# A change to a kernel

A Trainium2 kernel in raw Bass. Each change is traced through the code before it is run; then its result is given, and at the end why.

## The inputs

From the reference program:

~~~python
D_MODEL = 1024
BATCH = 1
SEQ = 256
DEPTH = 2
GRID_W = 64
CTX_LEN = 256
N_MIXERS = 2
N_ATTN_LAYERS = (DEPTH + 1) // 2
N_LRU_LAYERS = DEPTH // 2
HEAD_DIM = 64
N_HEADS = 16
N_KV_HEADS = 4
GROUP = N_HEADS // N_KV_HEADS
WINDOW = 128
ATTN_BLOCK = 128
ROPE_THETA = 10000.0
D_RNN = 1280
LRU_BLOCKS = 16
LRU_BLOCK_W = D_RNN // LRU_BLOCKS
CONV_W = 4
CONV_LEFT = 2
LRU_C = 8.0
N_EXPERTS = 64
TOP_K = 8
N_GROUPS = 8
TOPK_GROUPS = 4
D_EXPERT = 256
ROUTED_SCALE = 2.5
MOE_BLOCK = 128
RMS_EPS = 1e-6
kernel_name = 'hybrid_swa_sink_rglru_moe_dit'
~~~

The reference program's inputs, by name, type and shape:

~~~text
x: float32 [1, 256, 1024]
c: float32 [1, 1024]
ctx: float32 [1, 256, 1024]
c_ctx: float32 [1024]
ada_w: float32 [2, 1024, 6144]
ada_b: float32 [2, 6144]
norm1_g: float32 [2, 1024]
norm2_g: float32 [2, 1024]
attn_w_qkv: float32 [1, 1024, 1536]
attn_w_o: float32 [1, 1024, 1024]
attn_sink: float32 [1, 16]
lru_w_in: float32 [1, 1024, 2560]
lru_conv_w: float32 [1, 4, 1280]
lru_conv_b: float32 [1, 1280]
lru_wa: float32 [1, 2, 16, 80, 80]
lru_ba: float32 [1, 2, 1280]
lru_wx: float32 [1, 2, 16, 80, 80]
lru_bx: float32 [1, 2, 1280]
lru_lam: float32 [1, 2, 1280]
lru_w_out: float32 [1, 1280, 1024]
moe_router_w: float32 [2, 1024, 64]
moe_router_bias: float32 [2, 64]
moe_w_gate: float32 [2, 64, 1024, 256]
moe_w_up: float32 [2, 64, 1024, 256]
moe_w_down: float32 [2, 64, 256, 1024]
shared_w_gate: float32 [2, 1024, 256]
shared_w_up: float32 [2, 1024, 256]
shared_w_down: float32 [2, 256, 1024]
final_g: float32 [1024]
~~~

## The kernel

This version passes the check below. Parts that the changes do not touch are left out, as marked.

~~~python
import math
import concourse.bass as bass
from concourse import mybir
from contextlib import ExitStack
F32 = mybir.dt.float32
BF16 = mybir.dt.bfloat16
F32R = mybir.dt.float32r
I32 = mybir.dt.int32
U32 = mybir.dt.uint32
ALU = mybir.AluOpType
ACT = mybir.ActivationFunctionType
AX = mybir.AxisListType
P = 128
D = 1024
KD = D // P
SEQ = 256
CTX = 256
TOK = SEQ + CTX
LAT_TILES = SEQ // P
TILES = TOK // P
NMOD = 6
SH1, SC1, GATE1, SH2, SC2, GATE2 = range(NMOD)
EPS = 1e-6
GRID_W = 64
ROPE_THETA = 10000.0
HEADS = 16
KV = 4
GROUP = HEADS // KV
HD = 64
QD = HEADS * HD
# ... lines 31 to 33 left out
SCALE = HD ** -0.5
NEG = -1e30
RNN = 1280
# ... lines 37 to 42 left out
TOPK = 8
GROUPS = 8
PER_GROUP = EXPERTS // GROUPS
# ... lines 46 to 59 left out
FIELD = {}
# ... lines 61 to 65 left out
class Chain:
    def __init__(self, eng, sem):
        self.eng, self.sem, self.n = eng, sem, 0
# ... lines 69 to 74 left out
class Core:
    def __init__(self, nc, stack, ins, table, out):
        self.nc, self.stack, self.ins, self.out = nc, stack, ins, out
        self.table_dram = table
        self.mod_rows = nc.dram_tensor("mod_rows", (2, 2, NMOD * D), F32, kind="Internal").ap()
        self.h2_rows = nc.dram_tensor("h2_rows", (TOK, D), F32, kind="Internal").ap()
        self.y_rows = nc.dram_tensor("y_rows", (TOK * TOPK, D), F32, kind="Internal").ap()
        self.mod_layer = 0
        self.sems = []
    def sem(self, name):
        self.sems.append(self.nc.alloc_semaphore(name=name))
        return self.sems[-1]
# ... lines 87 to 92 left out
    def mod_slots(self, first, n):
        return self.mods[:, first:first + n, :] if first < 8 else self.mods_rest[:, first - 8:first - 8 + n, :]
    def mod(self, t, m):
        return self.mod_slots(MOD_SLOT[self.mod_layer][t // LAT_TILES][m], 1)[:, 0, :]
    def mod_source(self, layer, stream, a, b):
        rows = self.mod_rows[layer, stream, a * D:b * D]
        return rows.partition_broadcast(P).rearrange("p (m d) -> p m d", d=D)
# ... lines 100 to 186 stand in the diff
                dve.wait_ge(x_in, 48)
# ... lines 188 to 211 stand in the diff
        self.squared, self.rooted = g.sem(tag + "_squared"), g.sem(tag + "_rooted")
        self.steps, self.ready = g.sem(tag + "_steps"), g.sem(tag + "_ready")
    def act(self, act, t):
# ... lines 215 to 217 left out
        act.activation(g.root[:, t:t + 1], g.sumsq[:, t:t + 1], ACT.Sqrt, bias=g.eps[:, 0:1], scale=1.0 / D).then_inc(self.rooted, 1)
    def dve(self, dve, t):
        g, h = self.g, self.g.h[:, t, :]
        dve.wait_ge(self.rooted, t + 1)
        dve.reciprocal(g.rstd[:, t:t + 1], g.root[:, t:t + 1]).then_inc(self.steps, 1)
        dve.wait_ge(self.steps, 2 * t + 1 if self.shift else t + 1)
        rows = dve.scalar_tensor_tensor(h, g.x[:, t, :], g.rstd[:, t:t + 1], self.gain(t), ALU.mult, ALU.mult)
        if self.shift is None:
            rows.then_inc(self.ready, 1)
            return
        rows.then_inc(self.steps, 1)
        dve.wait_ge(self.steps, 2 * t + 2)
        dve.tensor_tensor(h, h, self.shift(t), ALU.add).then_inc(self.ready, 1)
def qkv_phase(g, qT, kT, v):
    nc, ins = g.nc, g.ins
    PAIRS = HEADS // 2
    CH = 256
    NCH = QKV // CH
    HALF_Q = QD // 2
    with ExitStack() as st:
        sb = lambda n, s, d=F32: st.enter_context(nc.sbuf_tensor(n, s, d))
        h_hi = sb("n1_h_hi", [P, KD, TOK], F32R)
        h_lo = sb("n1_h_lo", [P, KD, TOK], F32R)
        w_hi = sb("qkv_w_hi", [P, 2, KD, CH], F32R)
        w_lo = sb("qkv_w_lo", [P, 2, KD, CH], F32R)
# ... lines 243 to 248 stand in the diff
        w_first = [g.sem(f"qkv_w_first{m}") for m in range(WPARTS)]
        hturned, h_high, h_split, hi_s, lo_s = (g.sem("qkv_" + n) for n in ("hturned", "h_high", "h_split", "hi_s", "lo_s"))
# ... lines 251 to 254 left out
        BANKS = 3
        on_dve = lambda n: jobs[n][1] < LAT_TILES and jobs[n][0] < NCH - 1
# ... lines 257 to 262 stand in the diff
        with nc.Block() as block:
            @block.sync
            def _(sp):
                src = ins["attn_w_qkv"][0].rearrange("(p k) n -> p k n", k=KD)
                for n, (c, k0, k1) in enumerate(parts):
# ... lines 268 to 270 left out
                    if c < NCH - 2:
                        half, a = divmod(c, 2)
                        for s in range(2):
                            c0 = half * HALF_Q + s * (HALF_Q // 2) + a * (CH // 2)
                            sp.dma_start(w[:, c % 2, k0:k1, s * (CH // 2):(s + 1) * (CH // 2)],
                                         src[:, k0:k1, c0:c0 + CH // 2]).then_inc(done, 16)
                    else:
                        sp.dma_start(w[:, c % 2, k0:k1, :], src[:, k0:k1, c * CH:(c + 1) * CH]).then_inc(done, 16)
            def chunk_loaded(c):
                return 16 * sum((2 if b < NCH - 2 else 1) for b in range(1, c + 1) if b % 2 == c % 2)
            def turned_out(copy, m, done):
                kind, i = chunks[m]
                ps = g.ps[:, 6 + m % 2, :]
                if kind == "q":
                    copy(qT[:, i, :], ps).then_inc(done, 1)
                else:
                    copy(kT[0:HD, i, 0, :], ps[0:HD, :]).then_inc(done, 1)
# ... lines 288 to 323 left out
            def _(dve):
                chain = Chain(dve, chain_s)
                def rows_low(t):
                    for b in range(2):
                        dve.wait_ge(h_high, 2 * t + b + 1)
                        part = (slice(None), slice(4 * b, 4 * b + 4), slice(t * P, (t + 1) * P))
# ... lines 330 to 345 left out
                halves = lambda a: a.rearrange("p (h x s f) -> p h x s f", x=2, s=2, f=HD // 4)
                for n, (c, t) in enumerate(jobs):
# ... lines 348 to 352 left out
                    c0, s0 = (FIELD[f][0] + t * HD for f in ("rope_c", "rope_s"))
# ... lines 354 to 356 left out
                    chain.done(dve.tensor_tensor(heads(out), heads(ps), cos, ALU.mult))
                    for s in range(2):
                        last = chain.done(dve.tensor_tensor(halves(rot)[:, :, :, s, :], halves(ps)[:, :, :, 1 - s, :],
                                                            sin[:, None, :, s, :].to_broadcast([P, nh, 2, HD // 4]), ALU.mult))
# ... lines 361 to 366 stand in the diff
                    turned_out(dve.tensor_copy, m, turned_v)
# ... lines 368 to 373 stand in the diff
                    if t:
                        pe.wait_ge(h_split, 2 * t)
                    for k in range(KD):
                        last = pe.transpose(g.ps[:, k // 4, (k % 4) * P:(k % 4 + 1) * P], g.h[:, t, k::KD], g.ident)
                    last.then_inc(hturned, 1)
                turn_rows(0)
                for n, (c, t) in enumerate(jobs):
# ... lines 381 to 385 left out
                    for k in range(KD):
# ... lines 387 to 390 left out
                        tok = slice(t * P, (t + 1) * P)
                        for m, (h, wp) in enumerate(((h_hi, w_hi), (h_lo, w_hi), (h_hi, w_lo))):
                            cols = wp[:, c % 2, k, :]
                            if c < NCH - 2:
                                cols = cols.rearrange("p (s g d) -> p g s d", s=2, d=HD)
# ... lines 396 to 401 stand in the diff
                    if m >= 2:
                        pe.wait_ge(turned_a if m % 2 else turned_v, m // 2)
                    for t in range(TILES):
                        src = qk[:, t, (QD if kind == "k" else 0) + i * P:(QD if kind == "k" else 0) + (i + 1) * P]
                        last = pe.transpose(g.ps[:, 6 + m % 2, t * P:(t + 1) * P], src, g.ident)
                    last.then_inc(turned, 1)
def attention_phase(g, qT, kT, v, o):
    nc, ins = g.nc, g.ins
# ... lines 410 to 414 left out
    with ExitStack() as st:
        sb = lambda n, s, d=F32: st.enter_context(nc.sbuf_tensor(n, s, d))
# ... lines 417 to 427 left out
        HALF = HEADS // 2
        with nc.Block() as block:
            @block.sync
            def _(sp):
                sp.dma_start(sink[:], ins["attn_sink"][0].partition_broadcast(P)).then_inc(sink_in, 16)
# ... lines 433 to 479 left out
                def finish(n):
                    t, hs = n // 2, slice(n % 2 * HALF, (n % 2 + 1) * HALF)
                    dve.wait_ge(biased, HALF * (n + 1))
                    dve.tensor_tensor(sinkexp[:, t, hs], nbias[:, t, hs], sink[:, hs], ALU.add).then_inc(sink_arg, 1)
                    dve.wait_ge(sink_exp, n + 1)
                    dve.wait_ge(exped, HALF * (n + 1))
                    chain.link(dve.tensor_tensor(rowsum[:, t, hs], rowsum[:, t, hs], sinkexp[:, t, hs], ALU.add))
                    chain.link(dve.reciprocal(rowsum[:, t, hs], rowsum[:, t, hs]))
                    dve.wait_ge(mixed, HALF * (n + 1))
                    dve.tensor_tensor(o[:, t, n % 2 * 512:(n % 2 + 1) * 512].rearrange("p (h d) -> p h d", d=HD),
                                      g.ps[:, O_BANK + n % 2, :].rearrange("p (h d) -> p h d", d=HD),
                                      rowsum[:, t, hs, None].to_broadcast([P, HALF, HD]), ALU.mult).then_inc(o_evac, 1)
# ... lines 492 to 511 left out
            def _(act):
# ... lines 513 to 522 left out
                for u in range(len(units) + AHEAD):
                    if u < len(units):
# ... lines 525 to 530 left out
                        act.activation(prob[:, u % S_BANKS, k0:TOK], g.ps[:, u % S_BANKS, k0:TOK], ACT.Exp,
                                       bias=nbias[:, t, hd:hd + 1], scale=SCALE, accum_out=rowsum[:, t, hd:hd + 1]).then_inc(exped, 1)
                    if u >= LAG and (u - LAG) % 2 == 1 and u - LAG < len(units):
                        copy(u - LAG)
# ... lines 535 to 541 stand in the diff
        sb = lambda n, s, d=F32: st.enter_context(nc.sbuf_tensor(n, s, d))
# ... lines 543 to 549 stand in the diff
        w_ready = [g.sem(f"{tag}_w_ready{i}") for i in range(nk // WG)]
        turned, done, h_stored = g.sem(tag + "_turned"), g.sem(tag + "_done"), g.sem(tag + "_h_stored")
        hturned, hT_done = g.sem(tag + "_hturned"), g.sem(tag + "_hT_done")
        g.h_stored, g.h_stores = h_stored, tiles
        norm = NormRows(g, tag + "_n2", lambda t: g.mod(t, SH2), lambda t: g.mod(t, SC2))
# ... lines 555 to 568 stand in the diff
                    if rows > kp:
                        sp.wait_ge(padded[i % 2], i // 2 + 1)
                    sp.dma_start(w[0:kp, WG * i:WG * (i + 1), :], w_dram[:, WG * i:WG * (i + 1), :]).then_inc(w_ready[i], 16)
                for t in range(tiles):
                    sp.wait_ge(norm.ready, t + 1)
                    sp.dma_start(g.h2_rows[t * P:(t + 1) * P, :], g.h[:, t, :]).then_inc(h_stored, 16)
            @block.tensor
            def _(pe):
                def turn_rows(t):
                    pe.wait_ge(norm.ready, t + 1)
# ... lines 579 to 582 left out
                    last.then_inc(hturned, 1)
# ... lines 584 to 591 left out
                for t in range(tiles):
# ... lines 593 to 597 left out
                    for k in range(nk):
                        if t == 0 and k % WG == 0:
                            pe.wait_ge(w_ready[k // WG], 16)
                        for j in range(2):
# ... lines 602 to 607 stand in the diff
                turn_rows(tiles - 1)
            @block.scalar
            def _(act):
                for dst, stream, r0, r1 in late_mods:
                    act.dma_start(g.mod_slots(dst, r1 - r0), g.mod_source(g.mod_layer, stream, r0, r1)).then_inc(mod_in, 16)
                if src is not None:
# ... lines 614 to 617 left out
                def rows_turned(t):
                    act.wait_ge(hturned, t + 1)
# ... lines 620 to 622 left out
                for t in range(tiles):
                    act.wait_ge(added, t + 1)
# ... lines 625 to 630 left out
            def _(dve):
                if src is not None:
                    for t in range(tiles):
                        dve.wait_ge(turned, t + 1)
                        dve.tensor_copy(srcT[:, KD // 2:KD, t * P:(t + 1) * P],
                                        g.ps[:, 1, :].rearrange("p (k c) -> p k c", c=P)).then_inc(turned_v, 1)
                if rows > kp:
# ... lines 638 to 643 stand in the diff
                    dve.wait_ge(done, t + 1)
                    if t >= 2:
                        dve.wait_ge(added, t - 1)
                    y = g.ps[:, 4 + 2 * (t % 2):6 + 2 * (t % 2), :].rearrange("p a b -> p (a b)")
                    dve.tensor_tensor(gated[:, t % 2, :], y, g.mod(t, GATE1), ALU.mult).then_inc(gated_s, 1)
# ... lines 649 to 654 stand in the diff
        self.slot = sb(n + "slot", [P, tiles, EXPERTS])
        self.entry = sb(n + "entry", [P, tiles, EXPERTS, 3])
        self.expert = sb(n + "expert", [1, NBMAX], I32)
        self.count = sb(n + "count", [1, 1], I32)
class ExpertWeights:
    def __init__(self, g, sb, layer):
        ins, tag = g.ins, f"m{layer}_"
        self.wgu = sb(tag + "wgu", [P, 2, 2, KD, FE])
        self.wd = sb(tag + "wd", [P, 2, KF, D])
        self.wgu_in = [g.sem(f"{tag}wgu_in{q}") for q in range(2)]
        self.wd_in = [g.sem(f"{tag}wd_in{q}") for q in range(2)]
        self.gate_up_w = [ins[n][layer].rearrange("e (p k) f -> e p k f", k=KD) for n in ("moe_w_gate", "moe_w_up")]
        self.down_w = ins["moe_w_down"][layer].rearrange("e (p j) d -> e p j d", j=KF)
# ... lines 668 to 676 left out
class PairWeights:
    def __init__(self, g, sb, layer):
        ins, tag = g.ins, f"m{layer}_"
        self.wgu = sb(tag + "wgu", [P, 2, 2, KD, FE])
        self.wd = sb(tag + "wd", [P, 2, KF, D])
        self.gate_in, self.up_in, self.down_in = (g.sem(f"{tag}{n}_in") for n in ("gate", "up", "down"))
        self.gate_w, self.up_w = (ins[n][layer].rearrange("e (p k) f -> e p k f", k=KD) for n in ("moe_w_gate", "moe_w_up"))
        self.down_w = ins["moe_w_down"][layer].rearrange("e (p j) d -> e p j d", j=KF)
# ... lines 685 to 697 left out
def route_phase(g, layer, tiles, routes, weights):
    nc, ins = g.nc, g.ins
    tag = f"r{layer}"
    E, S = EXPERTS, slots_of(tiles)
    full = tiles * P // S
    with ExitStack() as st:
        sb = lambda n, s, d=F32: st.enter_context(nc.sbuf_tensor(f"{tag}_{n}", s, d))
        sem = lambda n: g.sem(f"{tag}_{n}")
# ... lines 706 to 713 left out
        gated = g.h[:, 2, :]
# ... lines 715 to 734 left out
        w_in, wgu_in, wd_in = sem("w_in"), sem("wgu_in"), sem("wd_in")
# ... lines 736 to 744 left out
            def _(sp):
                sp.dma_start(wr[:], ins["moe_router_w"][layer].rearrange("(p k) e -> p k e", k=KD)).then_inc(w_in, 16)
                sp.dma_start(rbias[:], ins["moe_router_bias"][layer].partition_broadcast(P)).then_inc(w_in, 16)
                sp.dma_start(wgu[:, 0, :, :], ins["shared_w_gate"][layer].rearrange("(p k) f -> p k f", k=KD)).then_inc(wgu_in, 16)
                sp.dma_start(wgu[:, 1, :, :], ins["shared_w_up"][layer].rearrange("(p k) f -> p k f", k=KD)).then_inc(wgu_in, 16)
                sp.dma_start(wd[:], ins["shared_w_down"][layer].rearrange("(p j) d -> p j d", j=KF)).then_inc(wd_in, 16)
                sp.wait_ge(g.h_stored, 16 * g.h_stores)
                weights.prefetch(sp)
# ... lines 753 to 807 left out
            def _(act):
                act.wait_ge(routed, 1)
                act.activation(score[:], g.ps[:, ROUTER, 0:tiles * E].rearrange("p (t e) -> p t e", e=E), ACT.Sigmoid).then_inc(scored, 1)
                for t in range(tiles):
                    act.wait_ge(gu_done, t + 1)
                    act.activation(act_g[:, t, :], g.ps[:, GU + t, 0:FE], ACT.Silu).then_inc(silued, 1)
                for t in range(tiles):
                    act.wait_ge(turned, t + 1)
                    if t >= 2:
                        act.wait_ge(y_done, t - 1)
                    act.activation(hidT[:, t % 2, :, :], g.ps[:, ROUTER, 0:FE].rearrange("p (j c) -> p j c", c=P), ACT.Copy).then_inc(hidT_s, 1)
# ... lines 819 to 906 left out
def expert_phase(g, layer, tiles, routes, weights):
    nc, ins = g.nc, g.ins
    tag = f"m{layer}"
    S = slots_of(tiles)
    last_token, last_row = tiles * P - 1, tiles * P * TOPK - 1
    with ExitStack() as st:
        sb = lambda n, s, d=F32: st.enter_context(nc.sbuf_tensor(f"{tag}_{n}", s, d))
        sem = lambda n: g.sem(f"{tag}_{n}")
# ... lines 915 to 1205 left out
def expert_pair_phase(g, layer, tiles, routes, weights):
    nc = g.nc
    tag = f"m{layer}"
    S = slots_of(tiles)
    last_token, last_row = tiles * P - 1, tiles * P * TOPK - 1
    half = (slice(0, S), slice(S, 2 * S))
    with ExitStack() as st:
        sb = lambda n, s, d=F32: st.enter_context(nc.sbuf_tensor(f"{tag}_{n}", s, d))
        sem = lambda n: g.sem(f"{tag}_{n}")
# ... lines 1215 to 1307 left out
                def project(i, a, loaded, done):
                    pe.wait_ge(loaded, 32 * i + 32)
                    pe.sem_inc(issue, 1)
                    for k in range(KD):
                        for s in range(2):
                            last = pe.matmul(g.ps[half[s], GU, a * FE:(a + 1) * FE], xT[:, k, half[s]], wgu[:, s, a, k, :],
                                             start=(k == 0), stop=(k == KD - 1))
                    last.then_inc(done, 1)
# ... lines 1316 to 1417 left out
def combine_phase(g, layer, tiles):
    nc = g.nc
    tag = f"c{layer}"
    H = D // 2
    jobs = [(t, h) for t in range(tiles) for h in range(2)]
    with ExitStack() as st:
        sb = lambda n, s, d=F32: st.enter_context(nc.sbuf_tensor(f"{tag}_{n}", s, d))
        rows = sb("rows", [P, 4, TOPK, H])
        total = sb("total", [P, 2, H])
        rows_in = [g.sem(f"{tag}_rows_in{q}") for q in range(4)]
        summed, pe_summed, scaled = g.sem(f"{tag}_summed"), g.sem(f"{tag}_pe_summed"), g.sem(f"{tag}_scaled")
        src = g.y_rows[0:tiles * P * TOPK, :].rearrange("(t p k) d -> t p k d", p=P, k=TOPK)
        added, mod_in, stored = g.sem(f"{tag}_added"), g.sem(f"{tag}_mod_in"), g.sem(f"{tag}_stored")
# ... lines 1431 to 1457 left out
            def _(pe):
                for t in range(tiles):
                    pe.wait_ge(rows_in[2 * (t % 2)], 16 * (t // 2 + 1))
                    if t >= 2:
                        pe.wait_ge(scaled, 2 * (t - 1))
                    for k in range(TOPK):
                        last = pe.matmul(g.ps[:, t % 2, :], g.ident, rows[:, 2 * (t % 2), k, :], start=(k == 0), stop=(k == TOPK - 1))
                    last.then_inc(pe_summed, 1)
            @block.scalar
            def _(act):
                for t in range(tiles):
                    act.wait_ge(added, 2 * (t + 1))
                    norm.act(act, t)
# ... lines 1471 to 1492 left out
BA, BX, LAM, CW, CB = 0, 2, 4, 6, 10
def lru_in_phase(g, par, uc, gate, hsum):
    nc, ins = g.nc, g.ins
    CH = 320
    CB_BLOCKS = CH // RW
# ... lines 1498 to 1500 left out
    with ExitStack() as st:
        sb = lambda n, s, d=F32: st.enter_context(nc.sbuf_tensor(n, s, d))
# ... lines 1503 to 1506 left out
        spare = g.mods[:].rearrange("p m d -> p (m d)")
# ... lines 1508 to 1512 left out
        w_ready = [g.sem(f"li_w_ready{q}") for q in range(2)]
        w_first = [g.sem(f"li_w_first{m}") for m in range(WPARTS)]
        hturned, h_high, h_split, hi_s, lo_s = (g.sem("li_" + n) for n in ("hturned", "h_high", "h_split", "hi_s", "lo_s"))
        par_in, par_turned, par_s = g.sem("li_par_in"), g.sem("li_par_turned"), g.sem("li_par_s")
        done, evac, turned, padded = g.sem("li_done"), g.sem("li_evac"), g.sem("li_turned"), g.sem("li_padded")
        padz, chain_s, conv, tap0 = g.sem("li_padz"), g.sem("li_chain"), g.sem("li_conv"), g.sem("li_tap0")
        order = list(range(RNN // CH, 2 * RNN // CH)) + list(range(RNN // CH))
        U = RNN // CH
# ... lines 1521 to 1531 left out
        with nc.Block() as block:
            @block.sync
            def _(sp):
                src = ins["lru_w_in"][0].rearrange("(p k) n -> p k n", k=KD)
                for n, (i, k0, k1) in enumerate(parts):
                    if i >= 2:
                        sp.wait_ge(lo_s, part_of(i - 2) + 1 if i > 2 else WPARTS)
                    sp.dma_start(w[:, i % 2, k0:k1, :], src[:, k0:k1, order[i] * CH:(order[i] + 1) * CH]).then_inc(
                        w_first[n] if i == 0 else w_ready[i % 2], 16)
            @block.gpsimd
            def _(pool):
                for i, name in enumerate(("lru_ba", "lru_bx", "lru_lam")):
                    pool.dma_start(praw[32 * i:32 * i + 32, 0, :], ins[name][0].rearrange("d (n c) -> (d n) c", c=RW)).then_inc(par_in, 16)
                pool.dma_start(praw[0:64, 1, :], ins["lru_conv_w"][0].rearrange("j (n c) -> (j n) c", c=RW)).then_inc(par_in, 16)
                pool.dma_start(praw[64:80, 1, :], ins["lru_conv_b"][0].rearrange("(n c) -> n c", c=RW)).then_inc(par_in, 16)
                pool.memset(upad, 0.0).then_inc(padz, 1)
                pool.wait_ge(padz, 1)
                pool.memset(uc[64:RP, :, :], 0.0).then_inc(padz, 1)
# ... lines 1550 to 1589 left out
            def _(act):
# ... lines 1591 to 1608 left out
                for n, (i, t) in enumerate(jobs):
# ... lines 1610 to 1618 left out
                    for m in blocks_after[n]:
# ... lines 1620 to 1625 left out
                        act.activation(uc[0:RW, m, :].rearrange("p (s c) -> p s c", s=2), upad[:, q, :, 0:SEQ], ACT.Identity,
                                       bias=col(CB, m), scale=col(CW, m)).then_inc(tap0, 1)
            @block.vector
            def _(dve):
                chain = Chain(dve, chain_s)
                def rows_low(t):
                    for b in range(2):
                        dve.wait_ge(h_high, 2 * t + b + 1)
                        part = (slice(None), slice(4 * b, 4 * b + 4), slice(t * P, (t + 1) * P))
# ... lines 1635 to 1664 left out
def lru_scan_phase(g, par, uc, gate, hsum):
    nc, ins = g.nc, g.ins
    IG = 4
    blocks = [(d, ch) for d in range(2) for ch in range(RB)]
# ... lines 1669 to 1675 stand in the diff
        wa = sb("wa", [RP, 2 * RB, RW])
# ... lines 1677 to 1679 left out
        r = g.mods[0:RW, :, :].rearrange("p m d -> p (m d)").rearrange("p (n c) -> p n c", c=TOK)[:, 0:SLOTS, :]
# ... lines 1681 to 1685 left out
        back = g.h[0:RW, 3, 2 * CTX:D].rearrange("p (b c) -> p b c", c=SEQ)
        w_in, wa_padded = [sem("w_in0"), sem("w_in1")], sem("wa_padded")
        w_done, zs, ln_s, chain_s = sem("w_done"), sem("zs"), sem("ln_s"), sem("chain")
# ... lines 1689 to 1694 stand in the diff
                for d in range(2):
                    for dst, name, zeroed in ((wa, "lru_wa", wa_padded), (wx, "lru_wx", padded)):
# ... lines 1697 to 1702 stand in the diff
                    if ch == 0:
                        pe.wait_ge(w_in[d], 32)
                    if j >= GB:
                        pe.wait_ge(sig, 2 * (j - GB + 1))
# ... lines 1707 to 1713 stand in the diff
                            c0 = (n % 2) * SEQ + t * P
                            last = pe.transpose(g.ps[0:RW, m, c0:c0 + P], gate[:, t, n * RW:(n + 1) * RW], g.ident)
                    last.then_inc(gturned, 1)
            @block.scalar
            def _(act):
# ... lines 1719 to 1723 left out
                def sigmoids(gi):
                    for j in groups[gi]:
# ... lines 1726 to 1730 left out
                        act.activation(r[:, j % SLOTS, :], g.ps[0:RW, 2 * (j % GB), :], ACT.Sigmoid, bias=col(BA)).then_inc(sig, 1)
                        if j >= IG:
                            act.wait_ge(bus, j - IG + 1)
                        act.activation(ig[:, j % IG, :], g.ps[0:RW, 2 * (j % GB) + 1, :], ACT.Sigmoid, bias=col(BX)).then_inc(sig, 1)
# ... lines 1735 to 1754 left out
            def _(pool):
                for n, t in enumerate((wx, hsum)):
                    pool.memset(t[64:RP, :, :], 0.0).then_inc(padded, 1)
                    pool.wait_ge(padded, n + 1)
                for j in range(len(blocks)):
                    n = j % SLOTS
                    pool.wait_ge(exps, 2 * j + 1)
                    if j >= 2:
                        pool.wait_ge(omts, j - 1)
                    pool.tensor_tensor(sq[:, j % 2, :], a[:, n, :], a[:, n, :], ALU.mult).then_inc(sqs, 1)
            @block.vector
            def _(dve):
# ... lines 1767 to 1785 left out
                def inputs(gi):
                    for j in groups[gi]:
                        dve.wait_ge(sig, 2 * j + 2)
                        dve.tensor_tensor(bu[:, j % SLOTS, :], ig[:, j % IG, :], uc[0:RW, blocks[j][1], :], ALU.mult).then_inc(bus, 1)
                def complements(gi):
                    for j in groups[gi]:
                        dve.wait_ge(exps, 2 * j + 2)
                        dve.wait_ge(sqs, j + 1)
                        dve.scalar_tensor_tensor(r[:, j % SLOTS, :], sq[:, j % 2, :], 1.0, r[:, j % SLOTS, :], ALU.add, ALU.mult).then_inc(omts, 1)
                def recur(gi):
                    for j in groups[gi]:
# ... lines 1797 to 1801 left out
                        lat, ctx = slice(0, SEQ), slice(SEQ, TOK)
                        if d == 0:
                            chain.link(dve.tensor_tensor_scan(hc[:, j % 2, :], A[:, ctx], B[:, ctx], 0.0, ALU.mult, ALU.add))
                            dve.tensor_tensor_scan(hsum[0:RW, ch, :], A[:, lat], B[:, lat], hc[:, j % 2, CTX - 1:CTX], ALU.mult, ALU.add).then_inc(scans, 1)
                        else:
                            rev = lambda v: v[:, ::-1]
                            chain.link(dve.tensor_tensor_scan(rev(hc[:, j % 2, :]), rev(A[:, ctx]), rev(B[:, ctx]), 0.0, ALU.mult, ALU.add))
                            chain.link(dve.tensor_tensor_scan(rev(back[:, j % 2, :]), rev(A[:, lat]), rev(B[:, lat]), hc[:, j % 2, 0:1], ALU.mult, ALU.add))
                            dve.tensor_tensor(hsum[0:RW, ch, :], hsum[0:RW, ch, :], back[:, j % 2, :], ALU.add).then_inc(scans, 1)
                inputs(0)
                for gi in range(len(groups)):
                    complements(gi)
# ... lines 1814 to 1819 stand in the diff
                    both = hsum[0:RW, 2 * m:2 * m + 2, :]
                    dve.tensor_tensor(both, both, g.ps[0:RW, m, :].rearrange("p (n c) -> p n c", n=2), ALU.mult).then_inc(gated, 1)
def backbone(nc, ins, table, out):
    with ExitStack() as stack:
        g = Core(nc, stack, ins, table, out)
        sb = lambda n, s, d=F32: stack.enter_context(nc.sbuf_tensor(n, s, d))
        g.table = sb("table", [P, TABLE_W])
        g.x = sb("x_stream", [P, TILES, D])
        g.ident_bf, g.before_bf, g.ones_bf = (sb(n, [P, P], BF16) for n in ("ident_bf", "before_bf", "ones_bf"))
        g.mask_bf = sb("mask_bf", [P, LAT_TILES * SEQ], BF16)
# ... lines 1830 to 1835 stand in the diff
        g.sumsq, g.root, g.rstd = (sb(n, [P, TILES]) for n in ("sumsq", "root", "rstd"))
        g.mods = sb("mods", [P, 8, D])
        with ExitStack() as layer:
            g.mods_rest = layer.enter_context(nc.sbuf_tensor("mods_rest", [P, 4, D], F32))
            ada_phase(g)
            turned = ExitStack()
            with ExitStack() as att:
                sb = lambda n, s, d=F32: att.enter_context(nc.sbuf_tensor(n, s, d))
                qT = sb("qT", [P, HEADS // 2, TOK])
                kT = sb("kT", [P, KV // 2, 2, TOK])
                v = sb("v", [P, TILES, KVD])
                qkv_phase(g, qT, kT, v)
# ... lines 1848 to 1854 stand in the diff
                route_phase(g, 0, TILES, routes, weights)
# ... lines 1856 to 1859 left out
        with ExitStack() as layer:
# ... lines 1861 to 1905 left out
    for layer, tiles in enumerate((TILES, LAT_TILES)):
# ... lines 1907 to 1913 left out
    row = (tok // GRID_W).astype(f)[:, None] * inv
# ... lines 1915 to 1921 left out
def kernel(**inputs):
# ... lines 1923 to 1927 left out
    arrays, ins = {}, {}
    for name in _INS:
        a = _np.ascontiguousarray(inputs[name])
        arrays[f"in_{name}"] = a
        ins[name] = nc.dram_tensor(f"in_{name}", a.shape, _mybir.dt.from_np(a.dtype), kind="ExternalInput").ap()
    arrays["in_table"] = shape_table()
    table = nc.dram_tensor("in_table", arrays["in_table"].shape, F32, kind="ExternalInput").ap()
# ... lines 1935 to 1938 left out
~~~

## The check

Each version is built for the chip and then run in the instruction-level simulator with its race detector on. The run must end, and the outputs must be finite and agree with the reference within bounds. A version can fail by a data race, a semaphore race, a deadlock, NaN or inf, wrong values, a read of memory that it has not written, or a refusal by the build. The simulator fills memory that was never written with NaN and refuses most reads of bytes that still belong to an earlier tile. The race detector takes semaphore waits and drains, with what follows from them, as order. Queue order serves between TensorE's matmuls and transposes, except in the row-tile case below; on another engine it does not order a compute instruction's write after an earlier compute instruction's read, whatever the distance. It also counts as data races, when nothing orders them, two engines on one PSUM bank and 32-partition quadrant, reads included; two matmuls from different row tiles of one tiling mode into one bank and quadrant; and two Pool instructions in which different Q7 cores both read or both write the same 16 partitions, the cores being counted from each operand's start partition. A wait on an engine's compute instruction covers its earlier compute instructions. Most reads of SBUF or PSUM bytes last written under another tensor's name are refused, padding included.

## Change 1, to the kernel above

~~~diff
--- before.py
+++ after.py
@@ -100,87 +100,113 @@
     def field(self, name, rows=P):
         a, b = FIELD[name]
         return self.table[0:rows, a:b]
+class AdaGroups:
+    W = 2 * D
+    TILES = 4
+    def __init__(self, g, tag, groups, bank, w, row, gains):
+        self.g, self.groups, self.bank, self.bufs = g, groups, bank, len(w)
+        self.count = len(groups) * KD
+        self.w, self.row, self.gains = w, row, gains
+        bufs = self.bufs
+        self.w_in = [g.sem(f"{tag}_w_in{i}") for i in range(bufs)]
+        self.small, self.used, self.added = g.sem(tag + "_small"), g.sem(tag + "_used"), g.sem(tag + "_added")
+        self.ready, self.stored = g.sem(tag + "_ready"), g.sem(tag + "_stored")
+    def scaled(self, n):
+        part = self.groups[n][1]
+        return {0: (slice(64, 128), "norm1_g", 2), 2: (slice(0, 64), "norm2_g", 0)}.get(part)
+    def smalls(self):
+        return sum(4 + (2 if self.scaled(n) else 0) for n in range(len(self.groups)))
+    def load_small(self, q):
+        ins = self.g.ins
+        for n, (layer, part) in enumerate(self.groups):
+            for j in range(self.TILES):
+                c0 = part * self.W + j * 512
+                q.dma_start(self.row[32 * j:32 * j + 32, n, :], ins["ada_b"][layer, c0:c0 + 512].partition_broadcast(32)).then_inc(self.small, 16)
+            if self.scaled(n):
+                _, name, first = self.scaled(n)
+                for j in range(2):
+                    rows = slice(32 * (first + j), 32 * (first + j) + 32)
+                    q.dma_start(self.gains[rows, :], ins[name][layer, j * 512:j * 512 + 512].partition_broadcast(32)).then_inc(self.small, 16)
+    def load(self, q, m):
+        n, k = divmod(m, KD)
+        layer, part = self.groups[n]
+        if m >= self.bufs:
+            q.wait_ge(self.used, m - self.bufs + 1)
+        src = self.g.ins["ada_w"][layer].rearrange("(p k) n -> p k n", k=KD)[:, k, part * self.W:(part + 1) * self.W]
+        q.dma_start(self.w[m % self.bufs], src).then_inc(self.w_in[m % self.bufs], 16)
+    def project(self, pe, m):
+        n, k = divmod(m, KD)
+        if k == 0 and n:
+            pe.wait_ge(self.added, n)
+        pe.wait_ge(self.w_in[m % self.bufs], 16 * (m // self.bufs + 1))
+        for j in range(self.TILES):
+            last = pe.matmul(self.g.ps[32 * j:32 * j + 32, self.bank, :], self.g.cs[:, k, :], self.w[m % self.bufs][:, j * 512:(j + 1) * 512],
+                             start=(k == 0), stop=(k == KD - 1))
+        last.then_inc(self.used, 1)
+    def finish(self, dve, n):
+        dve.wait_ge(self.small, 16 * self.smalls())
+        dve.wait_ge(self.used, KD * (n + 1))
+        dve.tensor_tensor(self.row[:, n, :], self.g.ps[:, self.bank, :], self.row[:, n, :], ALU.add).then_inc(self.added, 1)
+        dve.wait_ge(self.added, n + 1)
+        if self.scaled(n):
+            r = self.scaled(n)[0]
+            dve.scalar_tensor_tensor(self.row[r, n, :], self.row[r, n, :], 1.0, self.gains[r, :], ALU.add, ALU.mult).then_inc(self.ready, 1)
+        else:
+            dve.sem_inc(self.ready, 1)
+    def store(self, q, n):
+        layer, part = self.groups[n]
+        q.wait_ge(self.ready, n + 1)
+        for s in range(2):
+            for j in range(self.TILES):
+                c0 = part * self.W + j * 512
+                q.dma_start(self.g.mod_rows[layer, s:s + 1, c0:c0 + 512], self.row[32 * j + s:32 * j + s + 1, n, :]).then_inc(self.stored, 16)
+    def wait_stored(self, q, n):
+        q.wait_ge(self.stored, 16 * 2 * self.TILES * (n + 1))
 def ada_phase(g):
     nc, ins = g.nc, g.ins
-    HALF = NMOD * D // 2
-    BUFS = 4
-    NB = HALF // 512
     with ExitStack() as st:
         sb = lambda n, s, d=F32: st.enter_context(nc.sbuf_tensor(n, s, d))
-        wbuf = sb("ada_wbuf", [P, BUFS, HALF])
         craw = sb("ada_craw", [P, 2, KD])
-        cs = sb("ada_cs", [P, KD, 2])
-        row = sb("ada_row", [2, 2, HALF])
-        bias = sb("ada_bias", [2, 2, HALF])
-        gains = sb("ada_gains", [2, 2, D])
-        w_ready = [g.sem(f"ada_w_ready{i}") for i in range(BUFS)]
-        small = [g.sem(f"ada_small{i}") for i in range(2)]
-        c_ready, c_silu, used, bank_done = g.sem("ada_c_ready"), g.sem("ada_c_silu"), g.sem("ada_used"), g.sem("ada_bank_done")
-        evac, row_ready, mod_in = g.sem("ada_evac"), g.sem("ada_row_ready"), g.sem("mod_in0")
-        stored, x_in, consts = g.sem("ada_stored"), g.sem("x_in"), g.sem("consts")
-        tiles = [(l, h, k) for l in range(2) for h in range(2) for k in range(KD)]
-        halves = [(l, h) for l in range(2) for h in range(2)]
-        part = lambda h: slice(h * HALF, (h + 1) * HALF)
+        wbuf, arow, again = sb("ada0_w", [P, KD, 2 * D]), sb("ada0_row", [P, 1, 512]), sb("ada0_gains", [P, 512])
+        ada = AdaGroups(g, "ada0", [(0, 0)], 0, [wbuf[:, m, :] for m in range(KD)], arow, again)
+        c_ready, c_silu, cs_clear = g.sem("ada_c_ready"), g.sem("ada_c_silu"), g.sem("ada_cs_clear")
+        mod_in, x_in, consts = g.sem("mod_in0"), g.sem("x_in"), g.sem("consts")
         norm = NormRows(g, "n1", lambda t: g.mod(t, SH1), lambda t: g.mod(t, SC1))
         with nc.Block() as block:
             @block.sync
             def _(sp):
                 sp.dma_start(craw[:, 0, :], ins["c"].rearrange("o (p k) -> p (o k)", k=KD)).then_inc(c_ready, 16)
                 sp.dma_start(craw[:, 1, :], ins["c_ctx"].rearrange("(p k) -> p k", k=KD)).then_inc(c_ready, 16)
-                for n, (l, h, k) in enumerate(tiles):
-                    if n >= BUFS:
-                        half, chunk = divmod(n - BUFS, KD)
-                        if chunk == KD - 1:
-                            sp.wait_ge(bank_done, NB * (half + 1))
-                        else:
-                            sp.wait_ge(used, (KD - 1) * half + chunk + 1)
-                    src = ins["ada_w"][l].rearrange("(p k) n -> p k n", k=KD)[:, k, part(h)]
-                    sp.dma_start(wbuf[:, n % BUFS, :], src).then_inc(w_ready[n % BUFS], 16)
+                for m in range(ada.count):
+                    ada.load(sp, m)
+                ada.store(sp, 0)
+                ada.wait_stored(sp, 0)
+                for stream in range(2):
+                    sp.dma_start(g.mod_slots(2 * stream, 2), g.mod_source(0, stream, SH1, SC1 + 1)).then_inc(mod_in, 16)
             @block.gpsimd
             def _(pool):
+                ada.load_small(pool)
+                pool.dma_start(g.x[:, 0:LAT_TILES, :], ins["x"][0].rearrange("(t p) d -> p t d", p=P)).then_inc(x_in, 16)
+                pool.dma_start(g.x[:, LAT_TILES:TILES, :], ins["ctx"][0].rearrange("(t p) d -> p t d", p=P)).then_inc(x_in, 16)
                 pool.dma_start(g.table[:], g.table_dram).then_inc(x_in, 16)
-                for n, (l, h) in enumerate(halves):
-                    if n == 2:
-                        pool.dma_start(g.x[:, 0:LAT_TILES, :], ins["x"][0].rearrange("(t p) d -> p t d", p=P)).then_inc(x_in, 16)
-                        pool.dma_start(g.x[:, LAT_TILES:TILES, :], ins["ctx"][0].rearrange("(t p) d -> p t d", p=P)).then_inc(x_in, 16)
-                    if n >= 2:
-                        pool.wait_ge(row_ready, n - 1)
-                    pool.dma_start(bias[:, n % 2, :], ins["ada_b"][l, part(h)].partition_broadcast(2)).then_inc(small[n % 2], 16)
-                    pool.dma_start(gains[:, n % 2, :], ins["norm2_g" if h else "norm1_g"][l].partition_broadcast(2)).then_inc(small[n % 2], 16)
             @block.scalar
             def _(act):
                 act.wait_ge(c_ready, 32)
+                act.wait_ge(cs_clear, 1)
                 for s in range(2):
-                    act.activation(cs[:, :, s], craw[:, s, :], ACT.Silu).then_inc(c_silu, 1)
+                    act.activation(g.cs[:, :, s], craw[:, s, :], ACT.Silu).then_inc(c_silu, 1)
                 act.wait_ge(consts, 1)
                 act.wait_ge(x_in, 48)
                 for t in range(TILES):
                     norm.act(act, t)
-                for n, (l, h) in enumerate(halves):
-                    act.wait_ge(row_ready, n + 1)
-                    act.dma_start(g.mod_rows[l, :, part(h)], row[:, n % 2, :]).then_inc(stored, 16)
-                    if l == 0:
-                        act.wait_ge(stored, 16 * (n + 1))
-                        for dst, stream, a, b in MOD_LOADS[h]:
-                            act.dma_start(g.mod_slots(dst, b - a), g.mod_source(0, stream, a, b)).then_inc(mod_in, 16)
-                act.wait_ge(stored, 16 * len(halves))
-                act.wait_ge(mod_in, 16 * (len(MOD_LOADS[0]) + len(MOD_LOADS[1])))
             @block.tensor
             def _(pe):
                 pe.wait_ge(c_silu, 2)
-                for n, (l, h, k) in enumerate(tiles):
-                    pe.wait_ge(w_ready[n % BUFS], 16 * (n // BUFS + 1))
-                    for j in range(NB):
-                        if k == 0 and n:
-                            pe.wait_ge(evac, NB * (n // KD - 1) + j + 1)
-                        last = pe.matmul(g.ps[0:2, j, :], cs[:, k, :], wbuf[:, n % BUFS, j * 512:(j + 1) * 512],
-                                         start=(k == 0), stop=(k == KD - 1))
-                        if k == KD - 1:
-                            last.then_inc(bank_done, 1)
-                    if k < KD - 1:
-                        last.then_inc(used, 1)
+                for m in range(ada.count):
+                    ada.project(pe, m)
             @block.vector
             def _(dve):
+                dve.memset(g.cs[:], 0.0).then_inc(cs_clear, 1)
                 dve.memset(g.eps[:], EPS).then_inc(consts, 1)
                 dve.memset(g.ones_bf[:], 1.0)
                 dve.memset(g.ones[:], 1.0)
@@ -188,24 +214,12 @@
                 dve.tensor_copy(g.ident_bf[:], g.ident)
                 dve.tensor_copy(g.mask_bf[:], g.field("mask"))
                 dve.tensor_copy(g.before_bf[:], g.field("before"))
-                for n in range(len(halves)):
-                    dve.wait_ge(small[n % 2], 32 * (n // 2 + 1))
-                    if n >= 2:
-                        dve.wait_ge(stored, 16 * (n - 1))
-                    for j in range(NB):
-                        cols = slice(j * 512, (j + 1) * 512)
-                        dve.wait_ge(bank_done, NB * n + j + 1)
-                        dve.tensor_tensor(row[:, n % 2, cols], g.ps[0:2, j, :], bias[:, n % 2, cols], ALU.add).then_inc(evac, 1)
-                    dve.wait_ge(evac, NB * (n + 1))
-                    r = row[:, n % 2, D:2 * D]
-                    dve.scalar_tensor_tensor(r, r, 1.0, gains[:, n % 2, :], ALU.add, ALU.mult).then_inc(row_ready, 1)
-                    if n == 1:
-                        dve.wait_ge(mod_in, 16 * (len(MOD_LOADS[0]) + len(MOD_LOADS[1])))
-                        for t in range(TILES):
-                            norm.dve(dve, t)
-MOD_LOADS = [[(0, 0, 0, 3), (5, 1, 0, 3)], [(3, 0, 3, 5), (8, 0, 5, 6), (9, 1, 3, 6)]]
+                ada.finish(dve, 0)
+                dve.wait_ge(mod_in, 32)
+                for t in range(TILES):
+                    norm.dve(dve, t)
 MOD_LOADS1 = [(0, 0, 0, 2), (6, 1, 0, 2), (2, 0, 2, 6)]
-MOD_SLOT = [([0, 1, 2, 3, 4, 8], [5, 6, 7, 9, 10, 11]), ([0, 1, 2, 3, 4, 5], [6, 7])]
+MOD_SLOT = [([0, 1, 4, 5, 8, 9], [2, 3, 6, 7, 10, 11]), ([0, 1, 2, 3, 4, 5], [6, 7])]
 class NormRows:
     def __init__(self, g, tag, shift, gain):
         self.g, self.shift, self.gain = g, shift, gain
@@ -243,6 +257,10 @@
         w = qT[:].rearrange("p m c -> p (m c)").rearrange("p (q k c) -> p q k c", q=2, c=CH)
         qk = sb("qk", [P, TILES, QD + KVD])
         rot = g.h[:, 0, 0:CH]
+        wide = lambda a: a.rearrange("p m d -> p (m d)")
+        ada = AdaGroups(g, "ada1", [(0, 1), (0, 2)], 5, [wide(g.mods[:, 0:2, :]), wide(g.mods[:, 2:4, :]), wide(g.h[:, 2:4, :])],
+                        g.h[:, 1, :].rearrange("p (n c) -> p n c", c=512), g.h[:, 0, 512:1024])
+        g.mod_in = g.sem("mod_in1")
         w_ready = [g.sem(f"qkv_w_ready{q}") for q in range(2)]
         WPARTS = 4
         KW = KD // WPARTS
@@ -257,6 +275,7 @@
         count = lambda n, dve: sum(on_dve(m) == dve for m in range(n + 1))
         parts = [(0, m * KW, (m + 1) * KW) for m in range(WPARTS)] + [(c, 0, KD) for c in range(1, NCH)]
         part_of = lambda c: WPARTS + c - 1
+        ada_after = {4 + m + 2 * (m // KD): m for m in range(ada.count)}
         chunks = [("q", m) for m in range(PAIRS)] + [("k", m) for m in range(KV // 2)]
         def evacuated(eng, n):
             eng.wait_ge(evac_v if on_dve(n) else evac_a, count(n, on_dve(n)))
@@ -361,6 +380,9 @@
                     dve.wait_ge(chain_s, last)
                     dve.tensor_tensor(out, out, rot, ALU.add).then_inc(evac_v, 1)
                     dve.wait_ge(evac_v, count(n, True))
+                    if n == 4 + KD:
+                        ada.finish(dve, 0)
+                ada.finish(dve, 1)
                 dve.wait_ge(kz, 1)
                 for m in range(0, len(chunks), 2):
                     dve.wait_ge(turned, m + 1)
@@ -368,6 +390,15 @@
             @block.gpsimd
             def _(pool):
                 pool.memset(kT[:], 0.0).then_inc(kz, 1)
+                pool.wait_ge(hturned, TILES)
+                ada.load_small(pool)
+                for m in range(ada.count):
+                    ada.load(pool, m)
+                for n in range(2):
+                    ada.store(pool, n)
+                    ada.wait_stored(pool, n)
+                    for stream in range(2):
+                        pool.dma_start(g.mod_slots(4 + 4 * n + 2 * stream, 2), g.mod_source(0, stream, 2 + 2 * n, 4 + 2 * n)).then_inc(g.mod_in, 16)
             @block.tensor
             def _(pe):
                 def turn_rows(t):
@@ -396,6 +427,8 @@
                             last = pe.matmul(g.ps[:, 2 + n % BANKS, 0:CH], h[:, k, tok], cols,
                                              start=(k == 0 and m == 0), stop=(k == KD - 1 and m == 2))
                     last.then_inc(projected, 1)
+                    if n in ada_after:
+                        ada.project(pe, ada_after[n])
                 pe.wait_ge(evac_a, count(len(jobs) - 1, False))
                 pe.wait_ge(evac_v, count(len(jobs) - 1, True))
                 for m, (kind, i) in enumerate(chunks):
@@ -535,7 +568,7 @@
                     if u % HALF == 4 and u >= HALF and u < len(units):
                         sink_terms(u // HALF - 1)
                 sink_terms(len(units) // HALF - 1)
-def project_phase(g, tag, w_dram, kp, nk, tiles, srcT=None, src=None):
+def project_phase(g, tag, w_dram, kp, nk, tiles, srcT=None, src=None, spare=None):
     rows = kp if srcT is None else srcT.shape[0]
     nc = g.nc
     with ExitStack() as st:
@@ -543,7 +576,7 @@
         w = sb(tag + "_w", [rows, nk, D])
         if srcT is None:
             srcT = sb(tag + "_srcT", [P, KD, tiles * P])
-        gated = sb(tag + "_gated", [P, 2, D])
+        gated = src[:, 0:2, :] if src is not None else sb(tag + "_gated", [P, 2, D])
         WG = 2
         late_mods = MOD_LOADS1[2:] if g.mod_layer else []
         mod_in = g.sem(tag + "_mod_in")
@@ -555,14 +588,26 @@
         turned_a, turned_v = g.sem(tag + "_turned_act"), g.sem(tag + "_turned_dve")
         gated_s, added = g.sem(tag + "_gated_s"), g.sem(tag + "_added")
         padded = [g.sem(f"{tag}_padded{i}") for i in range(2)]
+        ada = None
+        if spare:
+            qs, ks, vs = spare
+            bufs = [qs[:, 4 * m:4 * m + 4, :].rearrange("p m c -> p (m c)") for m in range(2)] + [ks[:].rearrange("p a b c -> p (a b c)")]
+            ada = AdaGroups(g, "ada2", [(1, 0)], 2, bufs, vs[:, 0:2, :].rearrange("p a b -> p (a b)")[:, None, :],
+                            vs[:, 2:4, :].rearrange("p a b -> p (a b)"))
         with nc.Block() as block:
             def pad(eng, first):
                 for i in range(first, nk // WG, 2):
                     eng.memset(w[64:rows, WG * i:WG * (i + 1), :], 0.0).then_inc(padded[first], 1)
-            if rows > kp:
-                @block.gpsimd
-                def _(pool):
+            @block.gpsimd
+            def _(pool):
+                if rows > kp:
                     pad(pool, 1)
+                if ada:
+                    ada.load_small(pool)
+                    for m in range(ada.count):
+                        ada.load(pool, m)
+                    ada.store(pool, 0)
+                    ada.wait_stored(pool, 0)
             @block.sync
             def _(sp):
                 for i in range(nk // WG):
@@ -602,6 +647,9 @@
                             last = pe.matmul(g.ps[:, 4 + 2 * (t % 2) + j, :], srcT[:, k, t * P:(t + 1) * P],
                                              w[:, k, j * 512:(j + 1) * 512], start=(k == 0), stop=(k == nk - 1))
                     last.then_inc(done, 1)
+                    if ada:
+                        for m in range(2 * t, 2 * t + 2):
+                            ada.project(pe, m)
                     if t >= 2:
                         turn_rows(t - 2)
                 turn_rows(tiles - 2)
@@ -638,6 +686,8 @@
                     pad(dve, 0)
                 if late_mods:
                     dve.wait_ge(mod_in, 16 * len(late_mods))
+                else:
+                    dve.wait_ge(g.mod_in, 64)
                 for t in range(tiles):
                     if t:
                         norm.dve(dve, t - 1)
@@ -649,6 +699,8 @@
                     dve.wait_ge(gated_s, t + 1)
                     dve.tensor_tensor(g.x[:, t, :], g.x[:, t, :], gated[:, t % 2, :], ALU.add).then_inc(added, 1)
                 norm.dve(dve, tiles - 1)
+                if ada:
+                    ada.finish(dve, 0)
 class Routes:
     def __init__(self, sb, layer, tiles):
         n = f"l{layer}_"
@@ -1669,7 +1721,7 @@
     sizes = (4,) * 7 + (2, 2)
     groups = [range(sum(sizes[:i]), sum(sizes[:i + 1])) for i in range(len(sizes))]
     SLOTS = 2 * max(sizes)
-    GB = 4
+    GB = 3
     with ExitStack() as st:
         sb = lambda n, s, d=F32: st.enter_context(nc.sbuf_tensor("ls_" + n, s, d))
         sem = lambda n: g.sem("ls_" + n)
@@ -1689,6 +1741,9 @@
         rates, sig, bus, exps, sqs, omts, roots, scans = (sem(n) for n in ("rates", "sig", "bus", "exps", "sqs", "omts", "roots", "scans"))
         gturned, gated, acts, padded = sem("gturned"), sem("gated"), sem("acts"), sem("padded")
         lam = par[:, LAM * RB:(LAM + 2) * RB]
+        arow, again = sb("ada_row", [P, 2, 512]), sb("ada_gains", [P, 512])
+        bufs = [part.rearrange("p m d -> p (m d)") for part in (g.mods[:, 4:6, :], g.mods[:, 6:8, :], g.x[:, LAT_TILES:TILES, :])]
+        ada = AdaGroups(g, "ada3", [(1, 1), (1, 2)], 7, bufs, arow, again)
         with nc.Block() as block:
             @block.sync
             def _(sp):
@@ -1697,6 +1752,12 @@
                         if d == 0:
                             sp.wait_ge(zeroed, 1)
                         sp.dma_start(dst[0:RW, d * RB:(d + 1) * RB, :], ins[name][0, d].rearrange("n c f -> c n f")).then_inc(w_in[d], 16)
+                ada.load_small(sp)
+                for m in range(ada.count):
+                    ada.load(sp, m)
+                for n in range(2):
+                    ada.store(sp, n)
+                ada.wait_stored(sp, 1)
             @block.tensor
             def _(pe):
                 for j, (d, ch) in enumerate(blocks):
@@ -1707,7 +1768,10 @@
                     b = 2 * (j % GB)
                     pe.matmul(g.ps[0:RW, b, :], wa[:, d * RB + ch, :], uc[:, ch, :], start=True, stop=True)
                     pe.matmul(g.ps[0:RW, b + 1, :], wx[:, d * RB + ch, :], uc[:, ch, :], start=True, stop=True).then_inc(w_done, 1)
+                    if j % 2:
+                        ada.project(pe, j // 2)
                 pe.wait_ge(sig, 2 * len(blocks))
+                pe.wait_ge(ada.added, 2)
                 for m in range(RB // 2):
                     for n in (2 * m, 2 * m + 1):
                         for t in range(LAT_TILES):
@@ -1814,6 +1878,9 @@
                     if gi + 1 < len(groups):
                         inputs(gi + 1)
                     recur(gi)
+                    if gi == 5:
+                        ada.finish(dve, 0)
+                ada.finish(dve, 1)
                 dve.wait_ge(scans, len(blocks))
                 for m in range(RB // 2):
                     dve.wait_ge(gturned, m + 1)
@@ -1830,6 +1897,7 @@
         g.ones = sb("ones", [P, P])
         g.eps = sb("eps", [P, 1])
         g.ps = stack.enter_context(nc.psum_tensor("ps", [P, 8, 512], F32))
+        g.cs = sb("c_silu", [P, KD, 32])
         g.ident = g.field("ident")
         g.h = sb("h", [P, TILES, D])
         g.junk = sb("squares", [P, D], BF16)
@@ -1848,7 +1916,7 @@
                 o = sb("o", [P, TILES, QD])
                 attention_phase(g, qT, kT, v, o)
                 g.turned_rows(turned, "hT0", TILES)
-                project_phase(g, "ao", ins["attn_w_o"][0].rearrange("(p k) n -> p k n", k=KD), P, KD, TILES, src=o)
+                project_phase(g, "ao", ins["attn_w_o"][0].rearrange("(p k) n -> p k n", k=KD), P, KD, TILES, src=o, spare=(qT, kT, v))
             with ExitStack() as moe:
                 sb = lambda n, s, d=F32: moe.enter_context(nc.sbuf_tensor(n, s, d))
                 routes, weights = Routes(sb, 0, TILES), ExpertWeights(g, sb, 0)
~~~

### Trace

1. The hunks, in order.
 - `AdaGroups` is new: W=2048, 4 column tiles of 512, semaphores w_in, small, used, added, ready, stored.
 - `ada_phase` computes only group (0,0), bank 0, eight buffers of [P,2048]; `MOD_SLOT` is permuted and `MOD_LOADS` is dropped.
 - `qkv_phase` runs (0,1),(0,2) in bank 5, with buffers in `g.mods` slots 0-3 and `g.h[:,2:4]`, row in `g.h[:,1]`, gains in `g.h[:,0,512:1024]`.
 - `project_phase` runs (1,0) in bank 2, with buffers in qT, kT, v; `gated` becomes `src[:,0:2,:]`.
 - `lru_scan_phase` runs (1,1),(1,2) in bank 7, `GB` 4→3, buffers in `g.mods[:,4:8]` and `g.x[:,2:4]`.
 - `backbone` adds `g.cs` [P,8,32] and passes `spare`.

2. Matmul shape. `g.ps[32*j:32*j+32, bank, :]`, lhsT `g.cs[:, k, :]` [128,32], rhs [128,512]: M=32, K=128, N=512, one bank. The column tiles are j=0..3 in different quadrants, with row tile 0 throughout. The Trainium skill's PSUM page clears bits per bank × quadrant, so four open groups in one bank stay independent. All fp32; legal. The rows 2..31 of each quadrant come from zeroed columns of cs, as `dve.memset(g.cs[:], 0.0)` precedes the Silu writes through cs_clear.

3. First phase counts. groups [(0,0)]: `scaled(0)` has part 0, giving slice(64,128), norm1_g, first 2. smalls = 4+2 = 6, and load_small issues 4+2 DMAs: 96 matches. Columns 0..2047 are SH1 then SC1; tiles 2,3 (rows 64..127) are SC1. Correct. For part 2, columns 4096..6143 are SC2 (4) then GATE2 (5): tiles 0,1 are SC2, rows 0..63, norm2_g. Part 1 is GATE1, SH2: unscaled. Correct.
 gains rows 64..127 only are written and only those are read. `row` is wholly written, 4×32 rows.

4. `finish`: used ≥ 8(n+1), then tensor_tensor PSUM+SBUF into row, increments added; dve waits; scaled op increments ready. For an unscaled group `dve.sem_inc(self.ready, 1)` follows a wait on added, so the row is complete. Two groups in a list each raise ready once in order: group 0 by sem_inc, group 1 by engine. Is that a semaphore race? Both are by DVE, and the second increment is ordered after the first by queue and by the wait on added. Store waits ready ≥1, ≥2. No confusion.

5. The stored semaphore: store(n) issues 8 DMAs of 16, wait_stored is 128(n+1). In scan, stores of n=0 and n=1 are issued before the single `wait_stored(sp,1)` at 256, the full total. Fine. mod_rows shape (2,2,6144): source `self.row[32j+s:+1, n, :]` is [1,512], destination [1,512].

6. w_in semaphores: with bufs=3 each load m≥3 waits used ≥ m-2, that is project m-3 finished, which needed w_in[m-3]. So each semaphore has one load in flight. `small` is one semaphore awaited at its full total. Good.

7. Ada first phase consumer: sp writes mod slots 0..1 and 2..3 from stream 0 and 1, DRAM read after wait_stored. New MOD_SLOT layer 0: latent SH1,SC1 = 0,1; context 2,3. mod_in 32. x loads and table: x_in 48. ACT norm first needs consts and x_in. Removed ACT waits on stores are replaced by sp's wait and DVE's mod_in. `norm.dve` follows. Space: wbuf 8·2048·4 = 65536 B, less than the old 4·3072·4 = 49152 plus row/bias/gains 24576+24576+16384? Old total 114688; new 65536+2048+2048. Smaller. Does the DVE read ident `g.table` after an x_in wait? `dve.wait_ge(x_in, 48)` is kept.

8. qkv: Pool waits `hturned, TILES`: PE's turns of all h tiles. Buffers: mods slots 0-3 were read by norm1 in the earlier Block, ended. `g.h[:,2:4]`, `g.h[:,1]`, `g.h[:,0,512:]` are read by PE transposes only, covered by hturned 4, if the split reads PSUM. rows_low's source is left out; `h_high`, `hturned` names suggest PSUM → h_hi/h_lo. `rot = g.h[:,0,0:CH]` is columns 0..255, disjoint. Slot names: project loads write `g.mod_slots(4+4n+2·stream, 2)`: n=0: 4,5 and 6,7; n=1: 8,9 and 10,11 via mods_rest. Parts 2..4 → GATE1, SH2 → latent [4,5], context [6,7]; 4..6 → SC2, GATE2 → 8,9 and 10,11. MOD_SLOT latent [0,1,4,5,8,9], context [2,3,6,7,10,11]. Matches. Mod slots 4..7 are not w buffers (0..3).

9. qkv banks: turns use 0,1; projections `2 + n % BANKS` with 3 are 2,3,4; final transposes 6,7. Bank 5 is free. Jobs: NCH = QKV/256 = 1536/256 = 6, times 4 tiles = 24 jobs. ada_after keys: m=0..7 → 4..11; m=8..15 → 14..21. All below 24, so all 16 projections run. Finish 0 on DVE at `n == 4+KD` = 12, inside a loop over jobs that DVE may skip: `on_dve(n)` needs t<2 and c<5. If order is c-major, job 12 is c=3,t=0: on DVE. The jobs ordering is left out (lines 251-254). If the first jobs were otherwise ordered, n=12 may not be DVE's.   No printed line shows DVE missing job 12, and c-major order agrees with `c < NCH - 1` and with `ada_after` starting after four jobs.
   On that order PE at n=14 waits added ≥ 1, and DVE's finish(0) after job 12 needs used ≥ 8, raised after job 11. No cycle.

10. project_phase. `gated` aliases o slots 0,1, D=QD=1024. DVE waits `turned, t + 1` for every t before the first gated write, so the src transposes are complete. `spare`: qs[:,0:4], [:,4:8] are 2048 floats each, kT is 2·2·512 = 2048, v halves are 512 each. These tensors keep their names and are last read in the previous phase. Projects 2t, 2t+1 for t=0..3 make 8 = count; one group, so no wait on added. The banks of `turn_rows` (lines 579-582) are left out; bank 2 cannot be checked there. DVE waits `g.mod_in, 64` = 4 loads of 16. Good.

11. lru_scan counts. RB = 1280/80 = 16, so `blocks` has 32 entries; groups are 0-3, 4-7, 8-11, 12-15, 16-19, 20-23, 24-27, 28-29, 30-31. With GB=3 banks 0-5 are used and bank 7 is ada's. r covers 8·512 floats, slots 0..3 of `g.mods`; buffers are slots 4..7. The bank reuse `pe.wait_ge(sig, 2 * (j - GB + 1))` agrees with ACT's `2 * (j % GB)`. The final transposes into banks 0..7 wait for added 2.

12. PE's projections there: `if j % 2: ada.project(pe, j // 2)`. j=1 gives m=0, j=3 m=1, j=15 m=7, j=17 m=8, j=31 m=15. At m=8, divmod gives n=1, k=0, so `pe.wait_ge(self.added, n)` waits for added ≥ 1. Can DVE reach `finish(dve, 0)` by then?

13. The only increment of added is in finish, and finish(0) stands at `if gi == 5`, after recur(5). Before it DVE runs inputs(gi + 1) for gi=0..5. At gi=3 it runs inputs(4), blocks 16..19, each waiting `dve.wait_ge(sig, 2 * j + 2)`: j=16 needs 34, j=17 needs 36, j=18 needs 38.
 ACT raises sig 37 and 38 only by sigmoids of block 18, reading `g.ps[0:RW, 2 * (j % GB), :]` that PE must first fill. PE fills block 18 only after leaving project(8) at j=17. So PE waits for DVE's added, DVE waits for ACT's sig 38, ACT has no block 18 from PE. No other line raises sig or added, so the cycle closes on every schedule. If sigmoid waits on w_done stand in left-out lines, the matmul for 18 is behind the blocked wait in PE's own in-order stream, and sig cannot rise.

14. Remaining scan places, briefly: sp's loads m≥3 wait used, which stops at 8, so sp halts as well after loading m=10. It raises nothing that DVE or ACT needs. `dve.wait_ge(small…)` is satisfied: 4 + 4+2 = 10 DMAs, 160.

15. Weighing: the unseen banks in project_phase and unseen aliases in scan are only possible faults; earlier phases close on the printed counts. The cycle at j=17 in lru_scan_phase is certain on every schedule. The forecast is that the run stops in that phase with PE, ACT, DVE and sp waiting on one another.

Verdict before the run: it deadlocks (chance of passing: 4 in 100).

### Result

The version deadlocked.

~~~text
DeadlockException: Deadlock detected!
simulate(): machine quiescent with 7 timeline(s) still parked — deadlock:
  Core 0: PE waits for DVE, DVE waits for ACT, ACT waits for PE.
  The program has branches, so an instruction said to be still to come may never run.
  Core 0: PE is stuck at I-7136 (EventSemaphore, just before kernel.py:143): ada3_added (Sem146) is 0 and must be >= 1. DVE I-8044 (TensorTensor, kernel.py:149) would add 1, but comes 83 instructions after I-7899, where DVE is stuck; 1 more instruction would add to it.
  Core 0: DVE is stuck at I-7899 (TensorTensor, kernel.py:1853): ls_sig (Sem130) is 36 and must be >= 38. ACT I-7428 (Activation, kernel.py:1795) would add 1, but comes 1 instruction after I-7427, where ACT is stuck; 27 more instructions would add to it.
  Core 0: ACT is stuck at I-7427 (EventSemaphore, just before kernel.py:1795): ls_w_done (Sem125) is 18 and must be >= 19. PE I-7143 (Matmult, kernel.py:1770) would add 1, but comes 6 instructions after I-7136, where PE is stuck; 13 more instructions would add to it.
  Core 0: SP is stuck at I-7012 (DMACopy, kernel.py:136): ada3_used (Sem145) is 8 and must be >= 9. PE I-7140 (Matmult, kernel.py:143) would add 1, but comes 4 instructions after I-7136, where PE is stuck; 7 more instructions would add to it.
  Core 0: PL is stuck at I-7653 (EventSemaphore, just before kernel.py:1828): ls_exps (Sem132) is 32 and must be >= 33. ACT I-7445 (Activation, kernel.py:1804) would add 1, but comes 12 instructions after I-7427, where ACT is stuck; 31 more instructions would add to it.
~~~

## Trying a fix

Step 13 found it: PE's `ada3_added` 0 of 1 is the wait in project(8), DVE's `ls_sig` 36 of 38 is block 18, and ACT's `ls_w_done` 18 of 19 is its matmul. `if gi == 5:` must become a point after `inputs(3)` and before `inputs(4)`.

~~~diff
--- before.py
+++ after.py
@@ -1879,5 +1879,5 @@
                         inputs(gi + 1)
                     recur(gi)
-                    if gi == 5:
+                    if gi == 2:
                         ada.finish(dve, 0)
                 ada.finish(dve, 1)
~~~

At the end of gi=2 DVE has passed `inputs(3)`, so block 15 is projected and project(7) raises used to 8 without waiting for added. The failed run passed that point before sticking in `inputs(4)`, so finish(0) is reachable and frees PE at j=17. `finish(1)` needs only project(15). The risk is a hidden race or alias in left-out lines, or wrong values in the later phases, which have not run yet. Chance of passing: 80 in 100.

The patched version passed the check.

The run confirms that moving `finish(dve, 0)` cures the cycle; the patched version was not run on a chip. All projections stay, but DVE now waits for project(7) at gi=2. "must become a point after `inputs(3)`" is too strong: between blocks 17 and 18 inside `inputs(4)` would also serve, and so would a point after block 12 inside `inputs(3)`, since DVE has then seen sig at 26, the most that PE waits for on sig up to block 15 and project(7). "`finish(1)` needs only project(15)" omits its waits on small and added. The check asks for no other change.

## Why change 1 failed

The rule comes from the code: each engine runs its stream in order, and a wait ends only when its increment is executed. Before the change PE's loop over blocks had no wait on added, so DVE could run ahead safely.

A chip should hang too: nothing in the printed code raises these semaphores otherwise, and the Trainium skill's hang page names unsatisfiable waits as a cause. The version was not run on a chip.

The trace in hindsight. The forecast was right, by the real cause: steps 12 and 13 decided it, and step 14's halt of sp at used 8 is confirmed as well. Step 15 is loose in counting sp among engines "waiting on one another": the message's cycle is PE, DVE and ACT, no engine is shown waiting for SP, and Pool, which the step does not name, stops as well.

Step 7 is off in a side count: "Old total 114688" with gains "16384". The old gains `[2, 2, D]` take 2·1024·4 = 8192 bytes per partition, so those four buffers make 106496; the conclusion that the new set is smaller holds.

Step 9 rested on the left-out jobs order, step 8 on the left-out split and step 10 on the left-out banks. The patched version keeps those lines and passed, so the simulator accepts them; that says nothing of the chip.

To carry over. When one engine must wait for another's finish of group n before starting group n+1 inside an existing pipeline, check that the finish stands before any run-ahead wait of its own engine, here `inputs(gi + 1)`, on blocks queued behind that group start.
